# A change to a kernel

A Trainium2 kernel in Tile for eight cores. Each change is traced through the code before it is run; then its result is given, and at the end why.

## The inputs

From the reference program:

~~~python
D_MODEL = 2048
BATCH = 1
SEQ = 1024
DEPTH = 1
N_META = 16
D_ATTN = D_MODEL // 2
D_LRU = D_MODEL // 2
N_HEADS = 8
HEAD_DIM = D_ATTN // (2 * N_HEADS)
V_DIM = 2 * HEAD_DIM
N_LRU_BLOCKS = 8
LRU_BLOCK = D_LRU // N_LRU_BLOCKS
CONV_WIDTH = 4
LRU_C = 8.0
N_BUCKETS = 32
MAX_DISTANCE = 128
Q_BLOCK = 128
NORM_EPS = 1e-6
SUBLN_EPS = 1e-5
D_IN = 4 * D_ATTN + 2 * D_LRU
NEG_INF = -1e30
kernel_name = "hymba_diffattn_rglru_block"
_first_inputs = setup_float32
_narrow_inputs = setup_float32
~~~

The reference program's inputs, by name, type and shape, before any split over the cores:

~~~text
x: bfloat16 [1, 1024, 2048]
meta_tokens: bfloat16 [16, 2048]
rel_bias: bfloat16 [32, 8]
norm_g: bfloat16 [1, 2048]
w_in: bfloat16 [1, 2048, 6144]
conv_w: bfloat16 [1, 4, 1024]
conv_b: bfloat16 [1, 1024]
w_a: bfloat16 [1, 8, 128, 128]
b_a: bfloat16 [1, 1024]
w_x: bfloat16 [1, 8, 128, 128]
b_x: bfloat16 [1, 1024]
lru_lambda: bfloat16 [1, 1024]
lam_q1: bfloat16 [1, 64]
lam_k1: bfloat16 [1, 64]
lam_q2: bfloat16 [1, 64]
lam_k2: bfloat16 [1, 64]
subln_g: bfloat16 [1, 128]
w_out: bfloat16 [1, 2048, 2048]
final_g: bfloat16 [2048]
~~~

## The kernel

This version passes the check below.

~~~python
import math
import numpy as np
from concourse import mybir
import concourse.bass as bass
from concourse.masks import make_identity
BF = mybir.dt.bfloat16
F32 = mybir.dt.float32
ACT = mybir.ActivationFunctionType
ALU = mybir.AluOpType
AX = mybir.AxisListType
G = [list(range(8))]
W8 = ("core_a", "core_b", "hbm")
D = 2048
KT = 16
NM = 16
NT = 8
def input_shard_spec():
    return {
        "rel_bias": (None, W8),
        "conv_w": (None, None, W8),
        "conv_b": (None, W8),
        "b_a": (None, W8),
        "b_x": (None, W8),
        "lru_lambda": (None, W8),
        "w_a": (None, W8, None, None),
        "w_x": (None, W8, None, None),
        "w_out": (None, None, W8),
        "final_g": (W8,),
    }
def buckets():
    d = np.arange(128)
    big = 16 + (np.log(np.maximum(d, 1).astype(np.float32) / np.float32(16)) / np.float32(math.log(8.0)) * np.float32(16)).astype(np.int32)
    return np.where(d < 16, d, np.minimum(big, 31))
def kernel(tc, ins, outs):
    nc = tc.nc
    out = outs[0]
    x = ins["x"][0]
    pid = nc.sync.partition_id()
    from contextlib import ExitStack
    es = ExitStack()
    with es:
        cst = es.enter_context(tc.sbuf_pool(name="cst", bufs=1))
        wk = es.enter_context(tc.sbuf_pool(name="wk", bufs=2))
        ps = es.enter_context(tc.psum_pool(name="ps", bufs=4))
        att_all = [cst.tile([128, 8, 128], BF, name=f"att_all{j}") for j in range(NT)]
        CH = [(0, 2), (2, 5), (5, 8)]
        rec_all = [cst.tile([128, 8, (b - a) * 128], BF, name=f"rec_all{i}") for i, (a, b) in enumerate(CH)]
        z_all = [cst.tile([128, 8, 129], F32, name=f"z_all{j}") for j in range(NT)]
        cc = es.enter_context(tc.collective(replica_groups=G, shared_outs=[t[:] for t in att_all + rec_all + z_all], sems=19))
        sems = list(cc.sems)
        def allgather(dst, src):
            s = sems.pop()
            inc = cc.remote_dma_broadcast_einops(dst[:], src, remote_sem=s, repeat="R p f -> S p R f")
            cc.wait_inc(s, inc, acquire=[dst[:]])
        ident = cst.tile([128, 128], BF, name="ident")
        make_identity(nc, ident[:])
        identf = cst.tile([128, 128], F32, name="identf")
        make_identity(nc, identf[:])
        anti = cst.tile([128, 128], BF, name="anti")
        nc.gpsimd.memset(anti[:], 0.0)
        nc.gpsimd.affine_select(out=anti[:], in_=anti[:], compare_op=ALU.not_equal, fill=1.0, base=-127,
                                pattern=[[1, 128]], channel_multiplier=1)
        ones = cst.tile([128, 128], F32, name="ones")
        nc.vector.memset(ones[:], 1.0)
        mhalf = cst.tile([128, 1], F32, name="mhalf")
        nc.vector.memset(mhalf[:], -0.5)
        xts = {}
        def load_x(j):
            t = wk.tile([128, D], BF, name="xt", bufs=4)
            nc.sync.dma_start(out=t[:], in_=x[j * 128:(j + 1) * 128, :])
            xts[j] = t
        wt = cst.tile([128, KT, 6, 128], BF, name="wt")
        wv = ins["w_in"][0].rearrange("(k p) (s c) -> p k s c", p=128, s=6)
        def load_w(s):
            nc.sync.dma_start(out=wt[:, :, s, :], in_=wv[:, :, s, bass.ds(pid * 128, 128)])
        pr = cst.tile([25, 128], BF, name="pr")
        xm = cst.tile([NM, D], BF, name="xm")
        lams = cst.tile([128, 4, 64], BF, name="lams")
        rb_row = cst.tile([1, 32], BF, name="rb_row")
        wa = cst.tile([128, 2, 128], BF, name="wa")
        load_x(0)
        nc.scalar.dma_start(out=pr[0:16, :], in_=ins["norm_g"][0].rearrange("(k p) -> k p", p=128))
        nc.scalar.dma_start(out=xm[:], in_=ins["meta_tokens"][:, :])
        nc.sync.dma_start(out=rb_row[:], in_=ins["rel_bias"][:, :].rearrange("a b -> b a"))
        nc.sync.dma_start(out=pr[16:20, :], in_=ins["conv_w"][0])
        for i, n in enumerate(["conv_b", "b_a", "b_x", "lru_lambda", "subln_g"]):
            (nc.scalar if i < 3 else nc.sync).dma_start(out=pr[20 + i:21 + i, :], in_=ins[n][:, :])
        load_w(4)
        load_x(1)
        load_w(5)
        for i, n in enumerate(["lam_q1", "lam_k1", "lam_q2", "lam_k2"]):
            nc.gpsimd.dma_start(out=lams[:, i, :], in_=ins[n][0].partition_broadcast(128))
        nc.gpsimd.dma_start(out=wa[:, 0, :], in_=ins["w_a"][0, 0])
        nc.gpsimd.dma_start(out=wa[:, 1, :], in_=ins["w_x"][0, 0])
        load_w(1)
        load_w(0)
        load_x(2)
        load_w(2)
        load_w(3)
        load_x(3)
        prg = ps.tile([128, 16], BF, name="bk")
        nc.tensor.transpose(prg[:], pr[0:16, :], ident[0:16, 0:16])
        gcol = cst.tile([128, KT], F32, name="gcol")
        nc.vector.tensor_copy(gcol[:], prg[:])
        prp = ps.tile([128, 25], BF, name="bk")
        nc.tensor.transpose(prp[:], pr[:], ident[0:25, 0:25])
        prm = cst.tile([128, 25], F32, name="prm")
        nc.vector.tensor_copy(prm[:], prp[:])
        cw = [prm[:, 16 + i:17 + i] for i in range(4)]
        cb = prm[:, 20:21]
        hb = cst.tile([128, 2], F32, name="hb")
        nc.vector.tensor_scalar(hb[:], prm[:, 21:23], 0.5, None, ALU.mult)
        hba, hbx = hb[:, 0:1], hb[:, 1:2]
        gsub = cst.tile([128, 1], F32, name="gsub")
        nc.vector.tensor_scalar(gsub[:], prm[:, 24:25], 0.4, None, ALU.mult)
        sp = cst.tile([128, 4], F32, name="sp")
        nl = prm[:, 23:24]
        nc.vector.scalar_tensor_tensor(sp[:, 0:1], nl, -1.0, nl, ALU.mult, ALU.max)
        nc.scalar.activation(sp[:, 1:2], sp[:, 0:1], ACT.Exp, scale=-1.0)
        nc.scalar.activation(sp[:, 2:3], sp[:, 1:2], ACT.Ln, bias=1.0)
        nc.vector.tensor_scalar(sp[:, 3:4], nl, -1.0, 0.0, ALU.mult, ALU.max)
        sp4 = cst.tile([128, 2], F32, name="sp4")
        nc.vector.scalar_tensor_tensor(sp4[:, 0:1], sp[:, 2:3], 1.0, sp[:, 3:4], ALU.mult, ALU.add)
        nc.vector.tensor_scalar(sp4[:, 1:2], sp4[:, 0:1], -4.0, None, ALU.mult)
        nc.vector.tensor_scalar(sp4[:, 0:1], sp4[:, 0:1], 4.0, None, ALU.mult)
        p4, m4 = sp4[:, 0:1], sp4[:, 1:2]
        lt = cst.tile([128, 2, 64], F32, name="lt")
        ls = cst.tile([128, 4], F32, name="ls")
        nlam = cst.tile([128, 1], F32, name="nlam")
        for i in range(2):
            nc.vector.tensor_tensor(lt[:, i, :], lams[:, 2 * i, :], lams[:, 2 * i + 1, :], ALU.mult)
        nc.vector.reduce_sum(ls[:, 0:2], lt[:], axis=AX.X)
        nc.scalar.activation(ls[:, 2:4], ls[:, 0:2], ACT.Exp)
        nc.vector.scalar_tensor_tensor(nlam[:], ls[:, 3:4], -0.2, ls[:, 2:3], ALU.add, ALU.subtract)
        rb = cst.tile([1, 32], F32, name="rb")
        nc.gpsimd.tensor_copy(rb[:], rb_row[:])
        nc.gpsimd.tensor_scalar(rb[:], rb[:], rb[:, 31:32], None, ALU.subtract)
        rtab = cst.tile([1, 367], BF, name="rtab")
        nc.gpsimd.memset(rtab[:], 0.0)
        nc.gpsimd.memset(rtab[:, 240:367], -1e30)
        bk = buckets()
        for b in range(31):
            ds_ = np.nonzero(bk == b)[0]
            lo, hi = 239 - int(ds_[-1]), 240 - int(ds_[0])
            nc.gpsimd.tensor_copy(rtab[:, lo:hi], rb[:, b:b + 1].to_broadcast([1, hi - lo]))
        rdram = nc.dram_tensor("rdram", [1, 367], BF)
        nc.gpsimd.dma_start(out=rdram[:, :], in_=rtab[:])
        bwin = cst.tile([128, 240], BF, name="bwin")
        rsrc = rdram[:, :]
        nc.gpsimd.dma_start(out=bwin[:], in_=bass.AP(rsrc.tensor, rsrc.offset, [[1, 128], [1, 240]]))
        def fold_g(s, ns=1):
            for k in range(KT):
                w_ = wt[:, k, s:s + ns, :]
                nc.vector.tensor_scalar(w_, w_, gcol[:, k:k + 1], None, ALU.mult)
        hT = cst.tile([128, KT, 1040], BF, name="hT")
        rs = cst.tile([128, NT + 1, 4], F32, name="rs")
        RB = cst.tile([128, 1040], F32, name="RB")
        junk = cst.tile([128, D // 2], BF, name="junk")
        def norm(src, n, col, i, eng):
            tp = ps.tile([128, KT, 128], BF, name="s", bufs=2)
            for k in range(KT):
                nc.tensor.transpose(tp[:, k, 0:n], src[0:n, k * 128:(k + 1) * 128], ident[0:n, 0:n])
            nc.scalar.copy(hT[:, 0:6, col:col + n], tp[:, 0:6, 0:n])
            nc.vector.tensor_copy(hT[:, 6:16, col:col + n], tp[:, 6:16, 0:n])
            ss, r = rs[0:n, i, 0:1], rs[0:n, i, 1:2]
            for q in range(2):
                sc, acc = src[0:n, q * 1024:(q + 1) * 1024], rs[0:n, i, 2 + q:3 + q]
                if eng == 0:
                    nc.scalar.activation(junk[0:n, :], sc, ACT.Square, accum_out=acc)
                else:
                    nc.vector.tensor_tensor_reduce(junk[0:n, :], sc, sc, 1.0, 0.0, ALU.mult, ALU.add, acc)
            nc.vector.tensor_tensor(ss, rs[0:n, i, 2:3], rs[0:n, i, 3:4], ALU.add)
            nc.vector.tensor_scalar(ss, ss, 1.0 / D, 1e-6, ALU.mult, ALU.add)
            nc.gpsimd.tensor_tensor(r, ss, mhalf[0:n, :], ALU.pow)
            nc.vector.tensor_scalar(rs[0:n, i, 2:3], r, 0.5, None, ALU.mult)
            dg = wk.tile([128, 128], F32, name="dg")
            nc.vector.tensor_scalar(dg[0:n, 0:n], identf[0:n, 0:n], r, None, ALU.mult)
            bp = ps.tile([128, n], F32, name="bk")
            nc.tensor.matmul(bp[:], lhsT=ones[0:n, :], rhs=dg[0:n, 0:n], start=True, stop=True)
            nc.scalar.copy(RB[:, col:col + n], bp[:])
        kT = cst.tile([128, 1040], BF, name="kT")
        qT = cst.tile([128, 1024], BF, name="qT")
        V = cst.tile([128, NT, 128], BF, name="V")
        Vm = cst.tile([NM, 128], BF, name="Vm")
        SG = cst.tile([128, NT, 128], BF, name="SG")
        uT = cst.tile([128, 3 + 1040], BF, name="uT")
        nc.vector.memset(uT[:, 0:3], 0.0)
        def proj_T(s, c0, n):
            p = ps.tile([128, n], F32, name="bk")
            for k in range(KT):
                nc.tensor.matmul(p[:], lhsT=wt[:, k, s, :], rhs=hT[:, k, c0:c0 + n], start=k == 0, stop=k == KT - 1)
            return p
        def proj_vg(j):
            p = ps.tile([128, 256], F32, name="bk")
            for k in range(KT):
                nc.tensor.matmul(p[:], lhsT=hT[:, k, NM + j * 128:NM + (j + 1) * 128], rhs=wt[:, k, 2:4, :], start=k == 0, stop=k == KT - 1)
            nc.vector.tensor_scalar(V[:, j, :], p[:, 0:128], rs[:, j, 1:2], None, ALU.mult)
            tg = wk.tile([128, 128], F32, name="tg")
            nc.scalar.activation(tg[:], p[:, 128:256], ACT.Tanh, scale=rs[:, j, 2:3])
            nc.vector.scalar_tensor_tensor(SG[:, j, :], tg[:], 1.0, p[:, 128:256], ALU.add, ALU.mult)
        def proj_vmeta():
            p = ps.tile([NM, 128], F32, name="bk")
            for k in range(KT):
                nc.tensor.matmul(p[:], lhsT=hT[:, k, 0:NM], rhs=wt[:, k, 2, :], start=k == 0, stop=k == KT - 1)
            nc.vector.tensor_scalar(Vm[:], p[:], rs[0:NM, NT, 1:2], None, ALU.mult)
        hprev = [None]
        def lru(ci, a0, b0, gl):
            s0 = 0 if ci == 0 else NM + a0 * 128
            s1 = NM + b0 * 128
            n = s1 - s0
            nr = (b0 - a0) * 128
            off = n - nr
            cv = wk.tile([128, 400], F32, name="cv", bufs=1)[:, 0:n]
            cvb = wk.tile([128, 400], BF, name="cvb")[:, 0:n]
            nc.scalar.activation(cv, uT[:, s0:s0 + n], ACT.Identity, scale=cw[0], bias=cb)
            nc.vector.scalar_tensor_tensor(cv, uT[:, s0 + 1:s0 + 1 + n], cw[1], cv, ALU.mult, ALU.add)
            nc.vector.scalar_tensor_tensor(cv, uT[:, s0 + 2:s0 + 2 + n], cw[2], cv, ALU.mult, ALU.add)
            nc.vector.scalar_tensor_tensor(cvb, uT[:, s0 + 3:s0 + 3 + n], cw[3], cv, ALU.mult, ALU.add)
            pa = ps.tile([128, n], F32, name="bk")
            nc.tensor.matmul(pa[:], lhsT=wa[:, 0, :], rhs=cvb, start=True, stop=True)
            px = ps.tile([128, n], F32, name="bk")
            nc.tensor.matmul(px[:], lhsT=wa[:, 1, :], rhs=cvb, start=True, stop=True)
            ta = wk.tile([128, 400], F32, name="ta", bufs=1)[:, 0:n]
            ti = wk.tile([128, 400], F32, name="ti", bufs=1)[:, 0:n]
            nc.scalar.activation(ta, pa[:], ACT.Tanh, scale=0.5, bias=hba)
            nc.scalar.activation(ti, px[:], ACT.Tanh, scale=0.5, bias=hbx)
            a = wk.tile([128, 400], F32, name="a", bufs=1)[:, 0:n]
            nc.scalar.activation(a, ta, ACT.Exp, scale=m4, bias=m4)
            nc.scalar.activation(ta, ta, ACT.Tanh, scale=p4, bias=p4)
            a2 = wk.tile([128, 400], F32, name="cv", bufs=1)[:, 0:n]
            nc.scalar.activation(a2, a, ACT.Square)
            nc.vector.scalar_tensor_tensor(a2, a2, 1.0, ta, ALU.add, ALU.mult)
            nc.scalar.activation(a2, a2, ACT.Sqrt)
            if ci == 0:
                nc.gpsimd.memset(a2[:, 0:1], 1.0)
            nc.vector.scalar_tensor_tensor(ti, ti, 1.0, cvb, ALU.add, ALU.mult)
            nc.vector.scalar_tensor_tensor(ti, ti, 0.5, a2, ALU.mult, ALU.mult)
            h = wk.tile([128, 400], F32, name="hs", bufs=1)[:, 0:n]
            nc.vector.tensor_tensor_scan(h, a, ti, 0.0 if hprev[0] is None else hprev[0], ALU.mult, ALU.add)
            hl = wk.tile([128, 1], F32, name="hl")
            nc.vector.tensor_copy(hl[:], h[:, n - 1:n])
            hprev[0] = hl[:]
            tg = wk.tile([128, 400], BF, name="tgl", bufs=1)[:, 0:nr]
            nc.scalar.activation(tg, gl, ACT.Tanh, scale=0.5)
            nc.vector.scalar_tensor_tensor(tg, tg, 1.0, gl, ALU.add, ALU.mult)
            rc = wk.tile([128, 384], BF, name="rc")[:, 0:nr]
            nc.vector.scalar_tensor_tensor(rc, h[:, off:n], 0.5, tg, ALU.mult, ALU.mult)
            allgather(rec_all[ci], rc)
        def attention(j):
            L = 128 * (j + 1)
            N = L + NM
            split = N > 1024
            S, X = [], []
            for m in range(2):
                S.append(ps.tile([128, 1024], F32, name="s", bufs=2))
                X.append(ps.tile([128, NM], F32, name="bk") if split else None)
            segs = [([S[0][:, c:min(c + 512, N)], S[1][:, c:min(c + 512, N)]], c, min(512, N - c)) for c in range(0, min(N, 1024), 512)]
            if split:
                segs.append(([X[0][:], X[1][:]], 1024, NM))
            wc = max(0, 128 * j - 96)
            win = [(wc, N - wc, 240 - (N - wc))]
            for dst, c, w in segs:
                for m in range(2):
                    pr_ = slice(64 * m, 64 * m + 64)
                    hit = any(max(c, wc) < min(c + w, wc + ww) for wc, ww, _ in win)
                    nc.tensor.matmul(dst[m], lhsT=qT[pr_, j * 128:(j + 1) * 128], rhs=kT[pr_, c:c + w], start=True, stop=not hit)
            for wc, ww, b0 in win:
                for dst, c, w in segs:
                    lo, hi = max(c, wc), min(c + w, wc + ww)
                    if lo >= hi:
                        continue
                    for m in range(2):
                        nc.tensor.matmul(dst[m][:, lo - c:hi - c], lhsT=anti[:], rhs=bwin[:, b0 + lo - wc:b0 + hi - wc],
                                         start=False, stop=True)
            M = min(N, 1024)
            st = wk.tile([128, 16], F32, name="ast")
            E = []
            for m in range(2):
                nm = st[:, m:m + 1]
                nc.vector.reduce_max(nm, S[m][:, 0:M], axis=AX.X, negate=True)
                if split:
                    nc.vector.reduce_max(st[:, 4 + m:5 + m], X[m][:], axis=AX.X, negate=True)
                    nc.vector.tensor_tensor(nm, nm, st[:, 4 + m:5 + m], ALU.min)
                e = wk.tile([128, 1040], BF, name=f"e{m}")
                nc.scalar.activation(e[:, 0:M], S[m][:, 0:M], ACT.Exp, bias=nm, accum_out=st[:, 2 + m:3 + m])
                if split:
                    nc.scalar.activation(e[:, M:N], X[m][:], ACT.Exp, bias=nm, accum_out=st[:, 6 + m:7 + m])
                    nc.vector.tensor_tensor(st[:, 2 + m:3 + m], st[:, 2 + m:3 + m], st[:, 6 + m:7 + m], ALU.add)
                E.append(e)
            l1, l2 = st[:, 2:3], st[:, 3:4]
            nc.vector.reciprocal(st[:, 8:9], l2)
            nc.vector.scalar_tensor_tensor(st[:, 9:10], l1, nlam[:], st[:, 8:9], ALU.mult, ALU.mult)
            nc.vector.scalar_tensor_tensor(st[:, 10:11], l1, 1e-5, l1, ALU.mult, ALU.mult)
            P = E[0]
            nc.vector.tensor_scalar(E[1][:, 0:N], E[1][:, 0:N], st[:, 9:10], None, ALU.mult)
            nc.vector.tensor_tensor(P[:, 0:N], E[1][:, 0:N], E[0][:, 0:N], ALU.add)
            PT = wk.tile([128, NT, 128], BF, name="PT")
            PTm = wk.tile([NM, 128], BF, name="PTm")
            b = 0
            while b <= j:
                nb = min(4, j + 1 - b)
                tp = ps.tile([128, 4, 128], BF, name="bk")
                for i in range(nb):
                    nc.tensor.transpose(tp[:, i, :], P[:, NM + (b + i) * 128:NM + (b + i + 1) * 128], ident[:])
                if b == 0:
                    nc.scalar.copy(PT[:, b:b + nb, :], tp[:, 0:nb, :])
                else:
                    nc.vector.tensor_copy(PT[:, b:b + nb, :], tp[:, 0:nb, :])
                b += nb
            tp = ps.tile([NM, 128], BF, name="bk")
            nc.tensor.transpose(tp[:], P[:, 0:NM], ident[:])
            nc.vector.tensor_copy(PTm[:], tp[:])
            O = ps.tile([128, 128], F32, name="bk")
            for b in range(j + 1):
                nc.tensor.matmul(O[:], lhsT=PT[:, b, :], rhs=V[:, b, :], start=b == 0, stop=False)
            nc.tensor.matmul(O[:], lhsT=PTm[:], rhs=Vm[:], start=False, stop=True)
            sq = wk.tile([128, 128], F32, name="sq")
            nc.scalar.activation(sq[:], O[:], ACT.Square, accum_out=st[:, 11:12])
            nc.vector.scalar_tensor_tensor(st[:, 12:13], st[:, 11:12], 1.0 / 128, st[:, 10:11], ALU.mult, ALU.add)
            nc.gpsimd.tensor_tensor(st[:, 14:15], st[:, 12:13], mhalf[:], ALU.pow)
            nc.vector.tensor_tensor(st[:, 13:14], st[:, 14:15], rs[:, j, 1:2], ALU.mult)
            an = wk.tile([128, 128], BF, name="an")
            nc.vector.scalar_tensor_tensor(an[:], O[:], st[:, 13:14], SG[:, j, :], ALU.mult, ALU.mult)
            tp = ps.tile([128, 128], BF, name="bk")
            nc.tensor.transpose(tp[:], an[:], ident[:])
            at = wk.tile([128, 128], BF, name="at")
            nc.vector.tensor_scalar(at[:], tp[:], gsub[:], None, ALU.mult)
            allgather(att_all[j], at[:])
        wo = cst.tile([128, KT, 256], BF, name="wo")
        xs = cst.tile([128, NT, 256], BF, name="xs")
        fg = cst.tile([128, 256], BF, name="fg")
        def load_out():
            nc.sync.dma_start(out=wo[:], in_=ins["w_out"][0].rearrange("(k p) c -> p k c", p=128))
            nc.sync.dma_start(out=xs[:], in_=x.rearrange("(t p) d -> p t d", p=128)[:, :, bass.ds(pid * 256, 256)])
            nc.sync.dma_start(out=fg[:], in_=ins["final_g"][:].partition_broadcast(128))
        def outproj(j):
            ci = [i for i, (a, b) in enumerate(CH) if a <= j < b][0]
            o = (j - CH[ci][0]) * 128
            p = ps.tile([128, 256], F32, name="bk")
            for r in range(8):
                nc.tensor.matmul(p[:], lhsT=rec_all[ci][:, r, o:o + 128], rhs=wo[:, 8 + r, :], start=r == 0, stop=False)
            for r in range(8):
                nc.tensor.matmul(p[:], lhsT=att_all[j][:, r, :], rhs=wo[:, r, :], start=False, stop=r == 7)
            y = wk.tile([128, 256], F32, name="y")
            nc.vector.tensor_tensor(y[:], p[:], xs[:, j, :], ALU.add)
            z = wk.tile([128, 129], F32, name="z")
            sq = wk.tile([128, 256], BF, name="ysq", bufs=1)
            nc.scalar.activation(sq[:], y[:], ACT.Square, accum_out=z[:, 128:129])
            nc.vector.tensor_tensor(z[:, 0:128].bitcast(BF), y[:], fg[:], ALU.mult)
            allgather(z_all[j], z[:])
        def final(j):
            st = wk.tile([128, 2], F32, name="fst")
            zf = z_all[j][:]
            nc.vector.reduce_sum(st[:, 0:1], zf[:, :, 128], axis=AX.X)
            nc.vector.tensor_scalar(st[:, 0:1], st[:, 0:1], 1.0 / D, 1e-6, ALU.mult, ALU.add)
            nc.gpsimd.tensor_tensor(st[:, 1:2], st[:, 0:1], mhalf[:], ALU.pow)
            zz = z_all[j][:].bitcast(BF)[:, :, 0:256]
            nc.vector.tensor_scalar(zz, zz, st[:, 1:2], None, ALU.mult)
            nc.sync.dma_start(out=out[0, j * 128:(j + 1) * 128, :].rearrange("p (r c) -> p r c", r=8), in_=zz)
        norm(xts[0], 128, NM, 0, 0)
        norm(xm, NM, 0, NT, 0)
        fold_g(4)
        for ci, (a, b) in enumerate(CH):
            n = (b - a) * 128
            c0 = NM + a * 128
            p0 = 0 if ci == 0 else c0
            p1 = NM + b * 128
            for j in range(max(a, 1), b):
                if j not in xts:
                    load_x(j)
                norm(xts[j], 128, NM + j * 128, j, 0)
            u = proj_T(4, p0, p1 - p0)
            nc.vector.tensor_tensor(uT[:, 3 + p0:3 + p1], u[:], RB[:, p0:p1], ALU.mult)
            if ci == 0:
                fold_g(5)
            gp = proj_T(5, c0, n)
            gl = wk.tile([128, 384], BF, name="gl", bufs=1)[:, 0:n]
            nc.vector.tensor_tensor(gl, gp[:], RB[:, c0:p1], ALU.mult)
            lru(ci, a, b, gl)
            if ci == 0:
                fold_g(0, 2)
            k = proj_T(1, p0, p1 - p0)
            nc.vector.tensor_tensor(kT[:, p0:p1], k[:], RB[:, p0:p1], ALU.mult)
            q = proj_T(0, c0, n)
            nc.vector.scalar_tensor_tensor(qT[:, a * 128:b * 128], q[:], 0.125, RB[:, c0:p1], ALU.mult, ALU.mult)
            if ci == 0:
                fold_g(2, 2)
                proj_vmeta()
            for j in range(a, b):
                proj_vg(j)
                attention(j)
            if ci == 0:
                load_x(4)
                load_out()
            for j in range(a, b):
                outproj(j)
                final(j)
~~~

## The check

Each version is built for the chip and then run in the instruction-level simulator with its race detector on. The run must end, and the outputs must be finite and agree with the reference within bounds. A version can fail by a data race, a semaphore race, a deadlock, NaN or inf, wrong values, a read of memory that it has not written, or a refusal by the build. The simulator fills memory that was never written with NaN and refuses most reads of bytes that still belong to an earlier tile. Tile gives a tile its slot at its first write; tiles of one tag take their slots in the order in which the code first writes them, while other ready work may be reordered; a deadlock over slots is found when the kernel is built.

## Change 1, to the kernel above

~~~diff
--- before.py
+++ after.py
@@ -35,7 +35,6 @@
     nc = tc.nc
     out = outs[0]
     x = ins["x"][0]
-    pid = nc.sync.partition_id()
     from contextlib import ExitStack
     es = ExitStack()
     with es:
@@ -52,6 +51,7 @@
             s = sems.pop()
             inc = cc.remote_dma_broadcast_einops(dst[:], src, remote_sem=s, repeat="R p f -> S p R f")
             cc.wait_inc(s, inc, acquire=[dst[:]])
+        es.enter_context(tc.manual_schedule(engines={mybir.EngineType.PE, mybir.EngineType.SP}))
         ident = cst.tile([128, 128], BF, name="ident")
         make_identity(nc, ident[:])
         identf = cst.tile([128, 128], F32, name="identf")
@@ -66,109 +66,70 @@
         nc.vector.memset(mhalf[:], -0.5)
         xts = {}
         def load_x(j):
-            t = wk.tile([128, D], BF, name="xt", bufs=4)
+            t = wk.tile([128, D], BF, name="xt", bufs=5)
             nc.sync.dma_start(out=t[:], in_=x[j * 128:(j + 1) * 128, :])
             xts[j] = t
         wt = cst.tile([128, KT, 6, 128], BF, name="wt")
         wv = ins["w_in"][0].rearrange("(k p) (s c) -> p k s c", p=128, s=6)
         def load_w(s):
             nc.sync.dma_start(out=wt[:, :, s, :], in_=wv[:, :, s, bass.ds(pid * 128, 128)])
-        pr = cst.tile([25, 128], BF, name="pr")
-        xm = cst.tile([NM, D], BF, name="xm")
+        pr = cst.tile([24, 128], BF, name="pr")
+        xm = wk.tile([128, D], BF, name="xt", bufs=5)
         lams = cst.tile([128, 4, 64], BF, name="lams")
         rb_row = cst.tile([1, 32], BF, name="rb_row")
         wa = cst.tile([128, 2, 128], BF, name="wa")
+        nc.scalar.dma_start(out=xm[0:NM, :], in_=ins["meta_tokens"][:, :])
+        nc.scalar.dma_start(out=pr[0:16, :], in_=ins["norm_g"][0].rearrange("(k p) -> k p", p=128))
+        nc.scalar.dma_start(out=rb_row[:], in_=ins["rel_bias"][:, :].rearrange("a b -> b a"))
         load_x(0)
-        nc.scalar.dma_start(out=pr[0:16, :], in_=ins["norm_g"][0].rearrange("(k p) -> k p", p=128))
-        nc.scalar.dma_start(out=xm[:], in_=ins["meta_tokens"][:, :])
-        nc.sync.dma_start(out=rb_row[:], in_=ins["rel_bias"][:, :].rearrange("a b -> b a"))
-        nc.sync.dma_start(out=pr[16:20, :], in_=ins["conv_w"][0])
-        for i, n in enumerate(["conv_b", "b_a", "b_x", "lru_lambda", "subln_g"]):
-            (nc.scalar if i < 3 else nc.sync).dma_start(out=pr[20 + i:21 + i, :], in_=ins[n][:, :])
+        load_x(1)
+        pid = nc.sync.partition_id()
         load_w(4)
-        load_x(1)
+        load_w(1)
+        load_x(2)
+        load_w(0)
+        load_x(3)
+        load_x(4)
         load_w(5)
-        for i, n in enumerate(["lam_q1", "lam_k1", "lam_q2", "lam_k2"]):
-            nc.gpsimd.dma_start(out=lams[:, i, :], in_=ins[n][0].partition_broadcast(128))
+        load_w(2)
+        load_w(3)
+        nc.gpsimd.dma_start(out=pr[16:20, :], in_=ins["conv_w"][0])
+        for i, n in enumerate(["conv_b", "b_a", "b_x", "lru_lambda"]):
+            nc.gpsimd.dma_start(out=pr[20 + i:21 + i, :], in_=ins[n][:, :])
         nc.gpsimd.dma_start(out=wa[:, 0, :], in_=ins["w_a"][0, 0])
         nc.gpsimd.dma_start(out=wa[:, 1, :], in_=ins["w_x"][0, 0])
-        load_w(1)
-        load_w(0)
-        load_x(2)
-        load_w(2)
-        load_w(3)
-        load_x(3)
+        sg_row = cst.tile([1, 128], BF, name="sg_row")
+        nc.sync.dma_start(out=sg_row[:], in_=ins["subln_g"][:, :])
+        for i, n in enumerate(["lam_q1", "lam_k1", "lam_q2", "lam_k2"]):
+            nc.sync.dma_start(out=lams[:, i, :], in_=ins[n][0].partition_broadcast(128))
         prg = ps.tile([128, 16], BF, name="bk")
         nc.tensor.transpose(prg[:], pr[0:16, :], ident[0:16, 0:16])
         gcol = cst.tile([128, KT], F32, name="gcol")
         nc.vector.tensor_copy(gcol[:], prg[:])
-        prp = ps.tile([128, 25], BF, name="bk")
-        nc.tensor.transpose(prp[:], pr[:], ident[0:25, 0:25])
-        prm = cst.tile([128, 25], F32, name="prm")
-        nc.vector.tensor_copy(prm[:], prp[:])
-        cw = [prm[:, 16 + i:17 + i] for i in range(4)]
-        cb = prm[:, 20:21]
-        hb = cst.tile([128, 2], F32, name="hb")
-        nc.vector.tensor_scalar(hb[:], prm[:, 21:23], 0.5, None, ALU.mult)
-        hba, hbx = hb[:, 0:1], hb[:, 1:2]
-        gsub = cst.tile([128, 1], F32, name="gsub")
-        nc.vector.tensor_scalar(gsub[:], prm[:, 24:25], 0.4, None, ALU.mult)
-        sp = cst.tile([128, 4], F32, name="sp")
-        nl = prm[:, 23:24]
-        nc.vector.scalar_tensor_tensor(sp[:, 0:1], nl, -1.0, nl, ALU.mult, ALU.max)
-        nc.scalar.activation(sp[:, 1:2], sp[:, 0:1], ACT.Exp, scale=-1.0)
-        nc.scalar.activation(sp[:, 2:3], sp[:, 1:2], ACT.Ln, bias=1.0)
-        nc.vector.tensor_scalar(sp[:, 3:4], nl, -1.0, 0.0, ALU.mult, ALU.max)
-        sp4 = cst.tile([128, 2], F32, name="sp4")
-        nc.vector.scalar_tensor_tensor(sp4[:, 0:1], sp[:, 2:3], 1.0, sp[:, 3:4], ALU.mult, ALU.add)
-        nc.vector.tensor_scalar(sp4[:, 1:2], sp4[:, 0:1], -4.0, None, ALU.mult)
-        nc.vector.tensor_scalar(sp4[:, 0:1], sp4[:, 0:1], 4.0, None, ALU.mult)
-        p4, m4 = sp4[:, 0:1], sp4[:, 1:2]
-        lt = cst.tile([128, 2, 64], F32, name="lt")
-        ls = cst.tile([128, 4], F32, name="ls")
-        nlam = cst.tile([128, 1], F32, name="nlam")
-        for i in range(2):
-            nc.vector.tensor_tensor(lt[:, i, :], lams[:, 2 * i, :], lams[:, 2 * i + 1, :], ALU.mult)
-        nc.vector.reduce_sum(ls[:, 0:2], lt[:], axis=AX.X)
-        nc.scalar.activation(ls[:, 2:4], ls[:, 0:2], ACT.Exp)
-        nc.vector.scalar_tensor_tensor(nlam[:], ls[:, 3:4], -0.2, ls[:, 2:3], ALU.add, ALU.subtract)
-        rb = cst.tile([1, 32], F32, name="rb")
-        nc.gpsimd.tensor_copy(rb[:], rb_row[:])
-        nc.gpsimd.tensor_scalar(rb[:], rb[:], rb[:, 31:32], None, ALU.subtract)
-        rtab = cst.tile([1, 367], BF, name="rtab")
-        nc.gpsimd.memset(rtab[:], 0.0)
-        nc.gpsimd.memset(rtab[:, 240:367], -1e30)
-        bk = buckets()
-        for b in range(31):
-            ds_ = np.nonzero(bk == b)[0]
-            lo, hi = 239 - int(ds_[-1]), 240 - int(ds_[0])
-            nc.gpsimd.tensor_copy(rtab[:, lo:hi], rb[:, b:b + 1].to_broadcast([1, hi - lo]))
-        rdram = nc.dram_tensor("rdram", [1, 367], BF)
-        nc.gpsimd.dma_start(out=rdram[:, :], in_=rtab[:])
-        bwin = cst.tile([128, 240], BF, name="bwin")
-        rsrc = rdram[:, :]
-        nc.gpsimd.dma_start(out=bwin[:], in_=bass.AP(rsrc.tensor, rsrc.offset, [[1, 128], [1, 240]]))
-        def fold_g(s, ns=1):
+        def fold_g(s, ns=1, eng=None):
             for k in range(KT):
                 w_ = wt[:, k, s:s + ns, :]
-                nc.vector.tensor_scalar(w_, w_, gcol[:, k:k + 1], None, ALU.mult)
+                (eng or nc.vector).tensor_scalar(w_, w_, gcol[:, k:k + 1], None, ALU.mult)
         hT = cst.tile([128, KT, 1040], BF, name="hT")
         rs = cst.tile([128, NT + 1, 4], F32, name="rs")
         RB = cst.tile([128, 1040], F32, name="RB")
         junk = cst.tile([128, D // 2], BF, name="junk")
-        def norm(src, n, col, i, eng):
-            tp = ps.tile([128, KT, 128], BF, name="s", bufs=2)
-            for k in range(KT):
-                nc.tensor.transpose(tp[:, k, 0:n], src[0:n, k * 128:(k + 1) * 128], ident[0:n, 0:n])
-            nc.scalar.copy(hT[:, 0:6, col:col + n], tp[:, 0:6, 0:n])
-            nc.vector.tensor_copy(hT[:, 6:16, col:col + n], tp[:, 6:16, 0:n])
+        def transp(src, n, col, early):
+            for g in range(2):
+                tp = ps.tile([128, 8, 128], BF, name="bk") if not early else ps.tile([128, 16, 128], BF, name="s", bufs=2)
+                for i in range(8):
+                    k = g * 8 + i
+                    nc.tensor.transpose(tp[:, i, 0:n], src[0:n, k * 128:(k + 1) * 128], ident[0:n, 0:n])
+                dst = hT[:, g * 8:(g + 1) * 8, col:col + n]
+                if g == 0:
+                    nc.scalar.copy(dst, tp[:, 0:8, 0:n])
+                else:
+                    nc.vector.tensor_copy(dst, tp[:, 0:8, 0:n])
+        def stats(src, n, i, col):
             ss, r = rs[0:n, i, 0:1], rs[0:n, i, 1:2]
             for q in range(2):
                 sc, acc = src[0:n, q * 1024:(q + 1) * 1024], rs[0:n, i, 2 + q:3 + q]
-                if eng == 0:
-                    nc.scalar.activation(junk[0:n, :], sc, ACT.Square, accum_out=acc)
-                else:
-                    nc.vector.tensor_tensor_reduce(junk[0:n, :], sc, sc, 1.0, 0.0, ALU.mult, ALU.add, acc)
+                nc.scalar.activation(junk[0:n, :], sc, ACT.Square, accum_out=acc)
             nc.vector.tensor_tensor(ss, rs[0:n, i, 2:3], rs[0:n, i, 3:4], ALU.add)
             nc.vector.tensor_scalar(ss, ss, 1.0 / D, 1e-6, ALU.mult, ALU.add)
             nc.gpsimd.tensor_tensor(r, ss, mhalf[0:n, :], ALU.pow)
@@ -185,11 +146,13 @@
         SG = cst.tile([128, NT, 128], BF, name="SG")
         uT = cst.tile([128, 3 + 1040], BF, name="uT")
         nc.vector.memset(uT[:, 0:3], 0.0)
-        def proj_T(s, c0, n):
+        def proj_T(s, c0, n, evac):
             p = ps.tile([128, n], F32, name="bk")
             for k in range(KT):
                 nc.tensor.matmul(p[:], lhsT=wt[:, k, s, :], rhs=hT[:, k, c0:c0 + n], start=k == 0, stop=k == KT - 1)
-            return p
+                if k == 7:
+                    yield
+            evac(p)
         def proj_vg(j):
             p = ps.tile([128, 256], F32, name="bk")
             for k in range(KT):
@@ -204,18 +167,19 @@
                 nc.tensor.matmul(p[:], lhsT=hT[:, k, 0:NM], rhs=wt[:, k, 2, :], start=k == 0, stop=k == KT - 1)
             nc.vector.tensor_scalar(Vm[:], p[:], rs[0:NM, NT, 1:2], None, ALU.mult)
         hprev = [None]
-        def lru(ci, a0, b0, gl):
+        hs, gls = {}, {}
+        def lru_a(ci):
+            a0, b0 = CH[ci]
             s0 = 0 if ci == 0 else NM + a0 * 128
             s1 = NM + b0 * 128
             n = s1 - s0
-            nr = (b0 - a0) * 128
-            off = n - nr
             cv = wk.tile([128, 400], F32, name="cv", bufs=1)[:, 0:n]
             cvb = wk.tile([128, 400], BF, name="cvb")[:, 0:n]
             nc.scalar.activation(cv, uT[:, s0:s0 + n], ACT.Identity, scale=cw[0], bias=cb)
             nc.vector.scalar_tensor_tensor(cv, uT[:, s0 + 1:s0 + 1 + n], cw[1], cv, ALU.mult, ALU.add)
             nc.vector.scalar_tensor_tensor(cv, uT[:, s0 + 2:s0 + 2 + n], cw[2], cv, ALU.mult, ALU.add)
             nc.vector.scalar_tensor_tensor(cvb, uT[:, s0 + 3:s0 + 3 + n], cw[3], cv, ALU.mult, ALU.add)
+            yield 2
             pa = ps.tile([128, n], F32, name="bk")
             nc.tensor.matmul(pa[:], lhsT=wa[:, 0, :], rhs=cvb, start=True, stop=True)
             px = ps.tile([128, n], F32, name="bk")
@@ -240,11 +204,17 @@
             hl = wk.tile([128, 1], F32, name="hl")
             nc.vector.tensor_copy(hl[:], h[:, n - 1:n])
             hprev[0] = hl[:]
+            hs[ci] = h
+        def lru_b(ci):
+            a0, b0 = CH[ci]
+            nr = (b0 - a0) * 128
+            h, gl = hs[ci], gls[ci]
+            off = h.shape[1] - nr
             tg = wk.tile([128, 400], BF, name="tgl", bufs=1)[:, 0:nr]
             nc.scalar.activation(tg, gl, ACT.Tanh, scale=0.5)
             nc.vector.scalar_tensor_tensor(tg, tg, 1.0, gl, ALU.add, ALU.mult)
             rc = wk.tile([128, 384], BF, name="rc")[:, 0:nr]
-            nc.vector.scalar_tensor_tensor(rc, h[:, off:n], 0.5, tg, ALU.mult, ALU.mult)
+            nc.vector.scalar_tensor_tensor(rc, h[:, off:off + nr], 0.5, tg, ALU.mult, ALU.mult)
             allgather(rec_all[ci], rc)
         def attention(j):
             L = 128 * (j + 1)
@@ -294,6 +264,7 @@
             P = E[0]
             nc.vector.tensor_scalar(E[1][:, 0:N], E[1][:, 0:N], st[:, 9:10], None, ALU.mult)
             nc.vector.tensor_tensor(P[:, 0:N], E[1][:, 0:N], E[0][:, 0:N], ALU.add)
+            yield 3 if j < 4 else 4
             PT = wk.tile([128, NT, 128], BF, name="PT")
             PTm = wk.tile([NM, 128], BF, name="PTm")
             b = 0
@@ -310,6 +281,7 @@
             tp = ps.tile([NM, 128], BF, name="bk")
             nc.tensor.transpose(tp[:], P[:, 0:NM], ident[:])
             nc.vector.tensor_copy(PTm[:], tp[:])
+            yield 1
             O = ps.tile([128, 128], F32, name="bk")
             for b in range(j + 1):
                 nc.tensor.matmul(O[:], lhsT=PT[:, b, :], rhs=V[:, b, :], start=b == 0, stop=False)
@@ -321,6 +293,7 @@
             nc.vector.tensor_tensor(st[:, 13:14], st[:, 14:15], rs[:, j, 1:2], ALU.mult)
             an = wk.tile([128, 128], BF, name="an")
             nc.vector.scalar_tensor_tensor(an[:], O[:], st[:, 13:14], SG[:, j, :], ALU.mult, ALU.mult)
+            yield 2
             tp = ps.tile([128, 128], BF, name="bk")
             nc.tensor.transpose(tp[:], an[:], ident[:])
             at = wk.tile([128, 128], BF, name="at")
@@ -357,41 +330,169 @@
             zz = z_all[j][:].bitcast(BF)[:, :, 0:256]
             nc.vector.tensor_scalar(zz, zz, st[:, 1:2], None, ALU.mult)
             nc.sync.dma_start(out=out[0, j * 128:(j + 1) * 128, :].rearrange("p (r c) -> p r c", r=8), in_=zz)
-        norm(xts[0], 128, NM, 0, 0)
-        norm(xm, NM, 0, NT, 0)
+        rb = cst.tile([1, 32], F32, name="rb")
+        nc.gpsimd.tensor_copy(rb[:], rb_row[:])
+        nc.gpsimd.tensor_scalar(rb[:], rb[:], rb[:, 31:32], None, ALU.subtract)
+        rtab = cst.tile([1, 367], BF, name="rtab")
+        nc.gpsimd.memset(rtab[:], 0.0)
+        nc.gpsimd.memset(rtab[:, 240:367], -1e30)
+        bk = buckets()
+        for bi in range(31):
+            ds_ = np.nonzero(bk == bi)[0]
+            lo, hi = 239 - int(ds_[-1]), 240 - int(ds_[0])
+            nc.gpsimd.tensor_copy(rtab[:, lo:hi], rb[:, bi:bi + 1].to_broadcast([1, hi - lo]))
+        bwin = cst.tile([128, 240], BF, name="bwin")
+        rsrc = rtab[:]
+        nc.gpsimd.dma_start(out=bwin[:], in_=bass.AP(rsrc.tensor, rsrc.offset, [[rsrc.ap[0][0], 1], [1, 128], [1, 240]]))
+        secs = []
+        def tick():
+            for e in list(secs):
+                e[1] -= 1
+                if e[1] <= 0:
+                    try:
+                        e[1] = next(e[0]) or 1
+                    except StopIteration:
+                        secs.remove(e)
+        def begin(gen):
+            secs.append([gen, 0])
+        def unit(gen):
+            for _ in gen:
+                tick()
+            tick()
+        def cols(ci, meta):
+            a, b = CH[ci]
+            return (0 if ci == 0 and meta else NM + a * 128), NM + b * 128
+        def X(j):
+            if j not in xts:
+                load_x(j)
+            transp(xts[j], 128, NM + j * 128, j < 3)
+            tick()
+        def ST(j):
+            stats(xts[j], 128, j, NM + j * 128)
+        def U(ci):
+            p0, p1 = cols(ci, True)
+            unit(proj_T(4, p0, p1 - p0, lambda p: nc.vector.tensor_tensor(uT[:, 3 + p0:3 + p1], p[:], RB[:, p0:p1], ALU.mult)))
+            begin(lru_a(ci))
+        def GL(ci):
+            c0, c1 = cols(ci, False)
+            gl = wk.tile([128, 384], BF, name="gl", bufs=1)[:, 0:c1 - c0]
+            gls[ci] = gl
+            unit(proj_T(5, c0, c1 - c0, lambda p: nc.vector.tensor_tensor(gl, p[:], RB[:, c0:c1], ALU.mult)))
+        def K(ci):
+            p0, p1 = cols(ci, True)
+            unit(proj_T(1, p0, p1 - p0, lambda p: nc.vector.tensor_tensor(kT[:, p0:p1], p[:], RB[:, p0:p1], ALU.mult)))
+        def Q(ci):
+            c0, c1 = cols(ci, False)
+            unit(proj_T(0, c0, c1 - c0, lambda p: nc.vector.scalar_tensor_tensor(
+                qT[:, c0 - NM:c1 - NM], p[:], 0.125, RB[:, c0:c1], ALU.mult, ALU.mult)))
+        def VG(j):
+            proj_vg(j)
+            tick()
+        def A(j):
+            begin(attention(j))
+        def OP(j):
+            outproj(j)
+            tick()
+        transp(xm, NM, 0, True)
+        stats(xm, NM, NT, 0)
+        X(0)
+        X(1)
+        ST(0)
         fold_g(4)
-        for ci, (a, b) in enumerate(CH):
-            n = (b - a) * 128
-            c0 = NM + a * 128
-            p0 = 0 if ci == 0 else c0
-            p1 = NM + b * 128
-            for j in range(max(a, 1), b):
-                if j not in xts:
-                    load_x(j)
-                norm(xts[j], 128, NM + j * 128, j, 0)
-            u = proj_T(4, p0, p1 - p0)
-            nc.vector.tensor_tensor(uT[:, 3 + p0:3 + p1], u[:], RB[:, p0:p1], ALU.mult)
-            if ci == 0:
-                fold_g(5)
-            gp = proj_T(5, c0, n)
-            gl = wk.tile([128, 384], BF, name="gl", bufs=1)[:, 0:n]
-            nc.vector.tensor_tensor(gl, gp[:], RB[:, c0:p1], ALU.mult)
-            lru(ci, a, b, gl)
-            if ci == 0:
-                fold_g(0, 2)
-            k = proj_T(1, p0, p1 - p0)
-            nc.vector.tensor_tensor(kT[:, p0:p1], k[:], RB[:, p0:p1], ALU.mult)
-            q = proj_T(0, c0, n)
-            nc.vector.scalar_tensor_tensor(qT[:, a * 128:b * 128], q[:], 0.125, RB[:, c0:p1], ALU.mult, ALU.mult)
-            if ci == 0:
-                fold_g(2, 2)
-                proj_vmeta()
-            for j in range(a, b):
-                proj_vg(j)
-                attention(j)
-            if ci == 0:
-                load_x(4)
-                load_out()
-            for j in range(a, b):
-                outproj(j)
-                final(j)
+        prp = ps.tile([128, 24], BF, name="bk")
+        nc.tensor.transpose(prp[:], pr[:], ident[0:24, 0:24])
+        prm = cst.tile([128, 24], F32, name="prm")
+        nc.vector.tensor_copy(prm[:], prp[:])
+        cw = [prm[:, 16 + i:17 + i] for i in range(4)]
+        cb = prm[:, 20:21]
+        hb = cst.tile([128, 2], F32, name="hb")
+        nc.vector.tensor_scalar(hb[:], prm[:, 21:23], 0.5, None, ALU.mult)
+        hba, hbx = hb[:, 0:1], hb[:, 1:2]
+        sp = cst.tile([128, 4], F32, name="sp")
+        nl = prm[:, 23:24]
+        nc.vector.scalar_tensor_tensor(sp[:, 0:1], nl, -1.0, nl, ALU.mult, ALU.max)
+        nc.scalar.activation(sp[:, 1:2], sp[:, 0:1], ACT.Exp, scale=-1.0)
+        nc.scalar.activation(sp[:, 2:3], sp[:, 1:2], ACT.Ln, bias=1.0)
+        nc.vector.tensor_scalar(sp[:, 3:4], nl, -1.0, 0.0, ALU.mult, ALU.max)
+        sp4 = cst.tile([128, 2], F32, name="sp4")
+        nc.vector.scalar_tensor_tensor(sp4[:, 0:1], sp[:, 2:3], 1.0, sp[:, 3:4], ALU.mult, ALU.add)
+        nc.vector.tensor_scalar(sp4[:, 1:2], sp4[:, 0:1], -4.0, None, ALU.mult)
+        nc.vector.tensor_scalar(sp4[:, 0:1], sp4[:, 0:1], 4.0, None, ALU.mult)
+        p4, m4 = sp4[:, 0:1], sp4[:, 1:2]
+        ST(1)
+        U(0)
+        fold_g(0, 2)
+        K(0)
+        X(2)
+        Q(0)
+        ST(2)
+        X(3)
+        X(4)
+        ST(3)
+        ST(4)
+        U(1)
+        fold_g(5)
+        K(1)
+        GL(0)
+        lru_b(0)
+        sgp = ps.tile([128, 1], BF, name="bk")
+        nc.tensor.transpose(sgp[:], sg_row[:], ident[0:1, 0:1])
+        gsub = cst.tile([128, 1], F32, name="gsub")
+        nc.vector.tensor_scalar(gsub[:], sgp[:], 0.4, None, ALU.mult)
+        lt = wk.tile([128, 2, 64], F32, name="cv", bufs=1)
+        ls = cst.tile([128, 4], F32, name="ls")
+        nlam = cst.tile([128, 1], F32, name="nlam")
+        for i in range(2):
+            nc.vector.tensor_tensor(lt[:, i, :], lams[:, 2 * i, :], lams[:, 2 * i + 1, :], ALU.mult)
+        nc.vector.reduce_sum(ls[:, 0:2], lt[:], axis=AX.X)
+        nc.scalar.activation(ls[:, 2:4], ls[:, 0:2], ACT.Exp)
+        nc.vector.scalar_tensor_tensor(nlam[:], ls[:, 3:4], -0.2, ls[:, 2:3], ALU.add, ALU.subtract)
+        fold_g(2, 2)
+        Q(1)
+        proj_vmeta()
+        VG(0)
+        A(0)
+        VG(1)
+        load_x(5)
+        load_x(6)
+        load_x(7)
+        load_out()
+        GL(1)
+        lru_b(1)
+        A(1)
+        VG(2)
+        VG(3)
+        A(2)
+        X(5)
+        ST(5)
+        VG(4)
+        X(6)
+        ST(6)
+        A(3)
+        X(7)
+        ST(7)
+        K(2)
+        Q(2)
+        A(4)
+        U(2)
+        OP(0)
+        OP(1)
+        A(5)
+        GL(2)
+        lru_b(2)
+        final(0)
+        final(1)
+        VG(5)
+        A(6)
+        VG(6)
+        OP(2)
+        VG(7)
+        A(7)
+        final(2)
+        for j in range(3, 8):
+            OP(j)
+            if j > 3:
+                final(j - 1)
+        while secs:
+            tick()
+        final(7)
~~~

### Trace

1. Hunks in order.
   - `partition_id()` moves below the first loads.
   - `tc.manual_schedule` fixes PE and SP to program order.
   - `xt` goes to 5 slots, and `xm` joins that tag.
   - `pr` shrinks to 24 rows, `subln_g` gets `sg_row`, and loads are reordered over the queues.
   - `norm` splits into `transp` (tags `bk`/`s`) and `stats`.
   - `proj_T`, `lru_a` and `attention` become generators; `lru` splits into a and b around `hs`/`gls`.
   - `bwin` is read from SBUF `rtab` instead of `rdram`; `lt` takes tag `cv`.
   - The main loop becomes a hand-written list over `tick`, `begin` and `unit`.

2. `pid`: is it used before it is set? `load_w` reads it when called, and the first call, `load_w(4)`, follows `pid = nc.sync.partition_id()`. `load_out` is later still. This closes.

3. `xt` ring under fixed SP order. First writes run xm, x0, x1, x2, x3 (5 slots), then x4, which needs xm's slot. xm is released by `transp(xm...)` and `stats(xm...)`. Those need the scalar-queue load, `ident` and the `prg` transpose, which is earlier on PE. None needs an SP load behind `load_x(4)`. x5, x6 and x7 take the slots of x0, x1 and x2, whose readers X/ST(0..2) precede those loads. No cycle arises.

4. Space. xm's 4096 bytes in `cst` become a fifth `xt` slot of 4096 bytes. `lt` (512) leaves, and `sg_row` (256) enters. Growth is not positive. In PSUM, `s` is 2 x 4 KiB and `bk` is 4 x 2 KiB, which is 16 KiB. `transp`'s late tile is 8*128*2 = 2048 bytes, one bank.

5. `bwin` source: `[[rsrc.ap[0][0], 1], [1, 128], [1, 240]]`. Dim 0 holds one partition, and the later steps are elements; the last index is 127+239 = 366, inside 367. The SBUF page of the Trainium skill says that partitions come from dim 0 alone, and this pattern obeys that. The destination is [128, 240] with the same element count; whether the builder minds the extra unit dim is not shown.

6. `sgp`: a [1,128] transpose into [128,1] bf16. The PSUM page says an odd count zeroes the following half-word, which is padding of that bank here. `sg_row` is written by a sync DMA before the read.

7. Is `hs` (bufs=1) a deadlock? lru_a(1)'s scan is emitted in the mid tick of GL(0), before `lru_b(0)` reads h(0). The scan is on VectorE, which is not in the manual set, so lru_b(0) can go ahead of it. lru_b(0) needs gl(0), hence the second half of GL(0) on PE. Ahead of that on PE are only `pa` and `px`, which need `cvb` and `bk` slots. Their evacuations need ta and ti slots freed by lru_a(0). It closes as long as VectorE may reorder, which Tile allows.

8. `bk` with an open projection. The worst mid tick is GL(2): A(4) stage 2 takes 3 tiles, lru_a(2) takes 2, and p is held. The other three slots recycle, since each evacuation depends only on already emitted work, and slots come from a free pool. No cycle follows from the printed lines.

9. Now the ticks, numbering each `tick()` call. X(0)=1, X(1)=2, U(0)=3,4, K(0)=5,6, X(2)=7, Q(0)=8,9, X(3)=10, X(4)=11, U(1)=12,13, K(1)=14,15, GL(0)=16,17, Q(1)=18,19, VG(0)=20. lru_a(0) runs at 5 and 7, so hs[0] exists before lru_b(0). lru_a(1) runs at 14 and 16, so hs[1] exists before lru_b(1).

10. First attentions. A(0) starts at VG(1), tick 21. `yield 3` puts stage 2 at 24, `yield 1` stage 3 at 25, and `yield 2` stage 4 at 27. GL(1)=22,23, VG(2)=24, VG(3)=25, X(5)=26, VG(4)=27, X(6)=28, X(7)=29, K(2)=30,31, Q(2)=32,33, U(2)=34,35, OP(0)=36, OP(1)=37. A(1) starts at 24 and ends at 30. A(2) runs 26 to 32, and A(3) 29 to 35. OP(0) and OP(1) come after 27 and 30, so `att_all[0]` and `att_all[1]` are already gathered.

11. Middle. A(4) begins before U(2), so its stage 1 is at 34; `yield 4` puts stage 2 at 38, stage 3 at 39 and stage 4 at 41. lru_a(2) runs at 36 and 38, and lru_b(2) follows GL(2)=38,39. A(5) starts at 38, stage 2 is at 42, stage 3 at 43, stage 4 at 45. VG(5)=40, so V[5] precedes A(5)'s O.

12. Last trips. `A(6)` is followed by VG(6)=41, so stage 1 is at 41 with counter 4. OP(2)=42 gives 3, VG(7)=43 gives 2. A(7) begins; `final(2)` does not tick. Then the closing loop:
   - OP(3): outproj(3), tick 44. A6 counter is 1, A7 stage 1.
   - OP(4): att_all[4] was gathered at 41; tick 45. A5 stage 4, A6 stage 2.
   - OP(5): att_all[5] was gathered at 45; tick 46. A6 stage 3, `yield 2`.
   - OP(6): `outproj(6)` is emitted now, then tick 47, A6 counter 1.
   - OP(7): `outproj(7)` is emitted, then tick 48, A6 stage 4: `allgather(att_all[6], at[:])`.

13. Does anything else write `att_all[6]` before OP(6)? The only writer is `allgather(att_all[j], at[:])`, at the end of attention's stage 4, which first runs for j=6 at tick 48. `OP` calls `outproj(j)` before its `tick()`, so that tick cannot help. The matmul `lhsT=att_all[j][:, r, :]` of outproj(6) therefore precedes the write in program order. With dependencies tracked in traced order, the read has no producer to wait on.

14. The same for j=7. A(7) stage 1 is at 44, stage 2 at 48, and stages 3 and 4 come only in `while secs: tick()`. `outproj(7)` also reads `att_all[7]` with no earlier write. PE's fixed order makes it firm: A(6)'s `an` transpose stands behind outproj(6)'s matmuls.

15. What is met first. The bytes of `att_all[6]` were never written, so they are the simulator's NaN fill. The peers' broadcasts into the same tile are also unordered against this read, a possible race, but the read of unwritten memory holds on every schedule. The forecast is a failure by a read before the write, in outproj(6), with NaN or a race report as the lesser alternatives.

Verdict before the run: it reads memory that it has not written, or goes out of bounds (chance of passing: 4 in 100).

### Result

The version read memory that it had not written, or went out of bounds.

~~~text
concourse.bass_interp.WorkerFailure: Worker process crashed during simulation: 1 (exit code 1), 2 (exit code 1), 4 (exit code 1), 5 (exit code 1), 6 (exit code 1), 7 (exit code 1), 8 (exit code 1)
Worker 1 raised RuntimeError: Attempt to read data for sbuf tensor att_all6_109 (id: 12) accessed memory that's uninitialized
(The other workers' errors are in this exception's `raised`, and on stderr.)
~~~

## Trying a fix

Steps 12 to 14 found it: `att_all6_109`, read uninitialized on worker 1, is `att_all[6]`, used by `outproj(6)` before A(6)'s gather at tick 48. `OP(7)` has the same slip with `att_all[7]`. A repair must finish both attentions before those calls; draining `secs` in the closing loop does so.

~~~diff
--- before.py
+++ after.py
@@ -491,4 +491,6 @@
         final(2)
         for j in range(3, 8):
+            while j > 5 and secs:
+                tick()
             OP(j)
             if j > 3:
~~~

After OP(5), tick 46, the drain runs ticks 47 to 51, so both gathers precede `outproj(6)` and `outproj(7)`; OP(3) to OP(5) keep their places. No tile or semaphore is added: 8 + 3 + 8 gathers still use 19. PE now meets A(7)'s last stages before OP(6), but their slots depend only on earlier work. The remaining risk is a race or wrong value that the first read hid, chiefly in the new `bwin` source or the final steps. Chance of passing: 84 in 100.

The patched version passed the check.

The run confirms that both late gathers now precede their readers; no chip ran it. The fault is cured, with more order than needed: the drain before OP(6) also runs ticks 49 to 51, so on PE `outproj(6)` stands behind A(7)'s last two stages, though it needs only A(6)'s gather at tick 48. `OP` itself still checks nothing: for j below 6 the order rests on tick counts, so a loop that ticks until that attention has ended could stand there.

## Why change 1 failed

The cause turns on `cc.wait_inc`: this core's later accesses of the `acquire=` buffer wait for the count and its earlier ones do not, so a matmul emitted earlier has no producer. Before the change each chunk ran `attention(j)` to its end ahead of its `outproj` loop.

A chip would be harmed (not run): TensorE would multiply whatever SBUF held, giving wrong output for the last two row blocks.

The trace in hindsight. Steps 12 to 14 decided it, and their tick counts hold on a recount. No run showed the race that step 15 called possible, and the patched version passed with the race detector on.

Step 5 left open whether the builder accepts the unit dim in the `bwin` source. The program was built and reached simulation, and the patched version keeps that line, so this is settled for the check. Step 7 rested on VectorE reordering around the single `hs` slot, and step 8 on `bk` slots recycling. The patched version keeps both orders and passed.

To carry over. When a kernel's phases become generators advanced by a shared tick, count the ticks up to each consumer, and above all up to the last ones, where few units remain to drive the producers. Check that each gather is emitted before the read that its `acquire=` is meant to hold.
